# A change to a kernel

A Trainium2 kernel in raw Bass for eight cores. Each change is traced through the code before it is run; then its result is given, and at the end why.

## The inputs

From the reference program:

~~~python
D_MODEL = 1024
BATCH = 1
SEQ = 512
DEPTH = 1
MEM_LEN = 256
MLA_HEADS = 8
MLA_Q_RANK = 256
MLA_KV_RANK = 128
MLA_NOPE = 64
MLA_ROPE = 32
MLA_V = 64
ROPE_THETA = 10000.0
SB_HEADS = 8
SB_HEAD_DIM = 64
X_HEADS = 4
X_HEAD_DIM = 128
D_FF = -(-8 * D_MODEL // (3 * 256)) * 256
Q_BLOCK = 128
EPS = 1e-6
SB_WIDTH = SB_HEADS * SB_HEAD_DIM
IN_SPLITS = (MLA_Q_RANK, MLA_KV_RANK, MLA_ROPE, SB_WIDTH, SB_WIDTH, SB_WIDTH, D_MODEL, D_MODEL)
D_IN = MLA_Q_RANK + MLA_KV_RANK + MLA_ROPE + 3 * SB_WIDTH + 2 * D_MODEL
kernel_name = "hybrid_mla_stickbreaking_gated_block"
_drawn_inputs = setup_inputs
def setup_inputs(seed: int = 0) -> dict:
    key = jax.random.key(seed)
    ks = jax.random.split(key, 24)
    def w(k, shape, fan_in):
        return jax.random.normal(k, shape, jnp.float32) * (fan_in ** -0.5)
    def gain(k, shape):
        return 1.0 + 0.01 * jax.random.normal(k, shape, jnp.float32)
    L = DEPTH
    return {
        "x": jax.random.normal(ks[0], (BATCH, SEQ, D_MODEL), jnp.float32),
        "mem": jax.random.normal(ks[1], (BATCH, MEM_LEN, D_MODEL), jnp.float32),
        "positions": jnp.broadcast_to(jnp.arange(SEQ, dtype=jnp.int32)[None, :], (BATCH, SEQ)),
        "g_mix": gain(ks[2], (L, D_MODEL)),
        "w_in": w(ks[3], (L, D_MODEL, D_IN), D_MODEL),
        "b_gate": 0.01 * jax.random.normal(ks[4], (L, 2, D_MODEL), jnp.float32),
        "g_q_lat": gain(ks[5], (L, MLA_Q_RANK)),
        "w_uq": w(ks[6], (L, MLA_Q_RANK, MLA_HEADS * (MLA_NOPE + MLA_ROPE)), MLA_Q_RANK),
        "g_kv_lat": gain(ks[7], (L, MLA_KV_RANK)),
        "w_ukv": w(ks[8], (L, MLA_KV_RANK, MLA_HEADS * (MLA_NOPE + MLA_V)), MLA_KV_RANK),
        "w_a_proj": w(ks[9], (L, MLA_HEADS * MLA_V, D_MODEL), MLA_HEADS * MLA_V),
        "w_b_proj": w(ks[10], (L, SB_WIDTH, D_MODEL), SB_WIDTH),
        "w_o": w(ks[11], (L, D_MODEL, D_MODEL), D_MODEL),
        "g_x": gain(ks[12], (L, D_MODEL)),
        "g_mem": gain(ks[13], (L, D_MODEL)),
        "w_xq": w(ks[14], (L, D_MODEL, X_HEADS * X_HEAD_DIM), D_MODEL),
        "w_xkv": w(ks[15], (L, D_MODEL, 2 * X_HEADS * X_HEAD_DIM), D_MODEL),
        "w_xo": w(ks[16], (L, X_HEADS * X_HEAD_DIM, D_MODEL), X_HEADS * X_HEAD_DIM),
        "g_ffn": gain(ks[17], (L, D_MODEL)),
        "w_gate": w(ks[18], (L, D_MODEL, D_FF), D_MODEL),
        "w_up": w(ks[19], (L, D_MODEL, D_FF), D_MODEL),
        "w_down": w(ks[20], (L, D_FF, D_MODEL), D_FF),
        "g_final": gain(ks[21], (D_MODEL,)),
    }
def setup_inputs(seed=0):
    import zlib
    import numpy as np
    out = dict(_drawn_inputs(seed))
    spreads = {}
    factors = {'g_mix': 8.0,
     'b_gate': 8.0,
     'g_q_lat': 8.0,
     'g_kv_lat': 8.0,
     'g_x': 8.0,
     'g_mem': 8.0,
     'g_ffn': 8.0,
     'g_final': 5.482}
    for name, (base, spread) in spreads.items():
        noise = np.random.default_rng([zlib.crc32(name.encode()), seed]).standard_normal(out[name].shape)
        drawn = base * np.exp(spread * noise) if base else spread * noise
        out[name] = __import__('jax').numpy.asarray(drawn.astype(out[name].dtype))
    for name, factor in factors.items():
        out[name] = (out[name] * factor).astype(out[name].dtype)
    return out
~~~

## The kernel

This version passes the check below. Parts that the changes do not touch are left out, as marked.

~~~python
from contextlib import ExitStack
import concourse.bass as bass
import numpy as np
from concourse import mybir
from concourse.alu_op_type import AluOpType as ALU
F32 = mybir.dt.float32
F32R = mybir.dt.float32r
I32 = mybir.dt.int32
ACT = mybir.ActivationFunctionType
AX_X = mybir.AxisListType.X
CORES = 8
P = 128
S = 512
OWN = S // CORES
D = 1024
KD = D // P
NT = S // P
MEM = 256
NH, NOPE, ROPE, DV = 8, 64, 32, 64
QK = NOPE + ROPE
QR, KVR = 256, 128
SBD = 64
PAIRS = NH // 2
XH, XD = 4, 128
FF = 2816
FB = 512
NFB = -(-FF // FB)
FN = [min(FB, FF - b * FB) for b in range(NFB)]
EPS = 1e-6
MLA_SCALE = QK ** -0.5
SB_SCALE = SBD ** -0.5
X_SCALE = XD ** -0.5
NEG = -1.0e30
HALF_PI = float(np.pi / 2)
KB = 1024
C_CQ, C_CKV, C_SBQ = 0, QR, QR + KVR + ROPE
C_SBK, C_SBV = C_SBQ + 512, C_SBQ + 1024
C_G = C_SBV + 512
VC = (KVR + ROPE + 512) // 2
VREST = VC - KVR - ROPE
R_MIX, R_X, R_MEM, R_FFN, R_FINAL, R_Q = 0, 8, 16, 24, 32, 40
R_FREQ, R_QI, R_KI, R_POS, R_FIRST, R_KV, R_END = 42, 74, 75, 79, 84, 85, 86
UNITS = ([("va", 4 * VC)] * 2 + [("cq", KD * QR), ("sbk", 2048)] + [("vb", 4 * VC)] * 2 + [("sbq", 2048)] * 2
# ... lines 44 to 47 left out
    2, 3, 4, 6, 8, 13, 18, 19, 20, 22, 24, 25, 29, 31, 32, 34, 56, 67)
U_G = (9, 14)
OFFS = [0]
for _name, _cols in UNITS:
    OFFS.append(OFFS[-1] + P * _cols)
SPLIT = (0, 1, U_SBK1, U_VB, U_VB + 1, U_SBK2, U_XK, U_XV, U_XK2, U_XV2)
PIECES = (4, 4, 2, 1, 1, 2, 1, 2, 1, 1)
WARM = 10
X_CHUNKS = ((0, 1), (1, 2), (2, 3), (3, 4), (4, 6), (6, 8))
X_CHUNK = [c for c, (k0, k1) in enumerate(X_CHUNKS) for _ in range(k0, k1)]
V_PIECES = (((0, 1), (1, 2), (2, 3), (3, 4)), ((0, 2), (2, 4)))
HI_SLOT = (0, 1, 0, 1, 0, 0, 0, 0, 0, 0)
RING, S_X, S_M, S_ROWS, S_SCORES, S_EARLY, S_KEYS, S_HIGH, S_HI, SLOTS = 7, 7, 8, 9, (10, 11), (12, 13), (15, 16), 18, 19, 20
SLOT = [S_M, 1, 6, S_M, 4, 0, 3, 5, 2, S_M, S_X, 6, 4, S_HIGH, 0, 3, 1, S_M, 6, 5, 4, 2, S_X, 16, 0, 3, 15, 1, 11, 6, 10, 13, 12, 5, 4, 2, S_ROWS, 17]
SLOT += [16, 14, 0, 15, 11, 1, 6, 3, 10, S_HI, 13, 5, 2, 12, 14, 16, 0, 15, S_ROWS, 10, 6, 3, 2, 17, 1, 0, 16, S_ROWS, 10]
TURN = [SLOT[:u + 1].count(SLOT[u]) for u in range(U_END)]
def build(nc, x, xo, mem, small, bias, ukv, stream, out):
    with ExitStack() as ctx:
        arena0 = 16512
        at = [arena0]
        def sb_at(name, shape, dt, off):
            size = int(np.prod(shape[1:])) * 4
            assert off + size <= 229344, (name, off, size)
            return nc.alloc_sbuf_tensor_at(name, shape, dt, offset=off)
        def sb(name, shape, dt=F32):
            off = at[0]
            at[0] += (int(np.prod(shape[1:])) * 4 + 31) // 32 * 32
            return sb_at(name, shape, dt, off)
        def region(size):
            off = at[0]
            at[0] += size
            return off
        def sem(name):
            return ctx.enter_context(nc.semaphore(name))
        par = sb("par", [P, R_END])
        pos_f = sb("pos_f", [P, NT + 1])
        both_sides = sb_at("both_sides", [P, 2, OWN], F32, at[0])
        sums0 = at[0]
        ang, turns, sin_t, cos_t = (sb(n, [P, NT + 1, ROPE]) for n in ("ang", "turns", "sin_t", "cos_t"))
        ident, ones = sb("ident", [P, P]), sb("ones", [P, P])
        tri_r, ones_r = (sb_at(n, [P, P], F32R, at[0] + P * 4 * i) for i, n in enumerate(("tri_r", "ones_r")))
        neg_tri, neg_ones = sb("neg_tri", [P, P]), sb("neg_ones", [P, P])
# ... lines 90 to 93 left out
        stat = sb("stat", [P, 16])
        stat_x = sb("stat_x", [P, 16])
        key_rel = sb("key_rel", [P, NT])
        xo_t = sb("xo_t", [P, KD, OWN])
        slot_x = at[0]
        x2_t, x3_t, gain_end, h_x = (sb(n, [P, KD, OWN]) for n in ("x2_t", "x3_t", "gain_end", "h_x"))
        slot_m = at[0]
        m_a, m_t = sb("m_a", [P, S]), sb("m_t", [P, KD, OWN])
# ... lines 102 to 105 left out
        sq = sb("sq", [P, KD, OWN])
        gain_row = sb_at("gain_row", [P, S], F32, slot_x + 6 * KB)
        y_t = sb_at("y_t", [P, S], F32, at[0])
        h_own = sb("h_own", [P, KD, OWN])
# ... lines 110 to 174 left out
        ps = [ctx.enter_context(nc.psum_tensor(f"ps{b}", [P, S], F32)) for b in range(8)]
# ... lines 176 to 181 left out
        dve_step, act_step = sem("dve_step"), sem("act_step")
        unit_done, stat_mm, rs_ok = sem("unit_done"), sem("stat_mm"), sem("rs_ok")
# ... lines 184 to 197 left out
        z_mm, z_ok, l_ok, sp_ok, sums_ok, w_mm, a_ok, pvb_mm, ob_ok = map(
            sem, ("z_mm", "z_ok", "l_ok", "sp_ok", "sums_ok", "w_mm", "a_ok", "pvb_mm", "ob_ok"))
        mem_stat, mn_ok, mem_hi_ok, mem_lo_ok, xv_ok, xk_ok = map(sem, ("mem_stat", "mn_ok", "mem_hi_ok", "mem_lo_ok", "xv_ok", "xk_ok"))
        tri_ok, sp_hi_ok, sp_lo_ok, after_hi_ok, after_lo_ok = map(sem, ("tri_ok", "sp_hi_ok", "sp_lo_ok", "after_hi_ok", "after_lo_ok"))
# ... lines 202 to 207 left out
        f_row_ok, f_mm, f_exp_ok, f_ok = map(sem, ("f_row_ok", "f_mm", "f_exp_ok", "f_ok"))
        sides_ok, gain_ok, gain_mm, gain_row_ok = map(sem, ("sides_ok", "gain_ok", "gain_mm", "gain_row_ok"))
        sq4_ok, end_mm, y_ok = map(sem, ("sq4_ok", "end_mm", "y_ok"))
        def fl(ap):
            return ap.bitcast(F32)
        def cut(b, n, a=0):
            return ps[b][:, a:a + n * OWN].rearrange("p (k n) -> p k n", k=n)
        def halves_of(b, n, r=slice(0, P)):
            return ps[b][r, 0:n * P].rearrange("p (k i n) -> p k n i", k=n, i=2)
        def gate_up(b):
            return ps[3 + b % 2][:, 0:2 * FN[b] * OWN // P].rearrange("p (k i n) -> p k i n", i=2, n=OWN)
        def half_of(h):
            return slice(h // 2 * OWN, (h // 2 + 1) * OWN)
        def gain(row, n):
            return par[:, row:row + n].unsqueeze(2).to_broadcast([P, n, OWN])
        def tok(t):
            return slice(t * P, (t + 1) * P)
        class Steps:
            def __init__(self, eng, s):
                self.eng, self.sem, self.n = eng, s, 0
            def link(self, ins):
                ins.then_inc(self.sem, 1)
                self.n += 1
                self.eng.wait_ge(self.sem, self.n)
        def arrived(eng, u):
            eng.wait_ge(raw_in[SLOT[u]], 16 * TURN[u])
        def split_count(s, piece=0):
            return sum(PIECES[:s]) + piece + 1
        block = ctx.enter_context(nc.Block())
        @block.sync
        def _(sp_q):
            def unit(u):
                if SLOT[u] in SLOT[:u]:
                    sp_q.wait_ge(unit_done, max(v for v in range(u) if SLOT[v] == SLOT[u]) + 1)
                elif SLOT[u] == S_HIGH:
                    sp_q.wait_ge(unit_done, U_VB + 1)
                elif SLOT[u] in S_KEYS:
                    sp_q.wait_ge(unit_done, U_SBK2 + 1)
                elif SLOT[u] in S_SCORES:
                    sp_q.wait_ge(s_min_ok, PAIRS)
                elif SLOT[u] in S_EARLY:
                    sp_q.wait_ge(uv_mm, 1)
                    sp_q.wait_ge(z_ok, NT)
                elif SLOT[u] == S_ROWS:
                    sp_q.wait_ge(w_mm, NT)
                elif SLOT[u] == S_HI:
                    sp_q.wait_ge(unit_done, U_XV2 + 1)
                elif SLOT[u] > S_X:
                    sp_q.wait_ge(pvb_mm, 2)
                c = UNITS[u][1]
                if u == U_END - 1:
                    for i, done in enumerate((last_in, raw_in[SLOT[u]])):
                        part = stream[OFFS[u] + i * P * c // 2:OFFS[u] + (i + 1) * P * c // 2]
                        sp_q.dma_start(w_raw[SLOT[u]][:, i * c // 2:(i + 1) * c // 2], part.rearrange("(p c) -> p c", p=P)).then_inc(done, 16)
                    return
                sp_q.dma_start(w_raw[SLOT[u]][:, 0:c], stream[OFFS[u]:OFFS[u + 1]].rearrange("(p c) -> p c", p=P)).then_inc(raw_in[SLOT[u]], 16)
            def x_chunk(c):
                k0, k1 = X_CHUNKS[c]
                sp_q.dma_start(x_t[:, k0:k1, :], x[P * k0 * S:P * k1 * S].rearrange("(p k n) -> p k n", p=P, n=S)).then_inc(x_in[c], 16)
            def va_piece(s, p):
                k0, k1 = V_PIECES[s][p]
                done = va_in[s][p] if p < len(va_in[s]) else raw_in[SLOT[s]]
                sp_q.dma_start(w_raw[SLOT[s]][:, k0 * VC:k1 * VC],
                               stream[OFFS[s] + P * k0 * VC:OFFS[s] + P * k1 * VC].rearrange("(p c) -> p c", p=P)).then_inc(done, 16)
            for k in range(4):
                x_chunk(k)
                va_piece(0, k)
            for n in range(2):
                x_chunk(4 + n)
                va_piece(1, n)
            sp_q.dma_start(xo_t[:, :, :], xo).then_inc(xo_in, 16)
            unit(U_SBK1)
            unit(U_CQ)
            for u in range(U_VB, U_END):
                unit(u)
                if u == U_SBQ:
                    sp_q.dma_start(w_kv[:, :], ukv).then_inc(ukv_in, 16)
                    sp_q.dma_start(mem_t[:, :, :], mem).then_inc(mem_in, 16)
            for i in range(2):
                sp_q.wait_ge(y_ok, i + 1)
                sp_q.dma_start(out[:, i * 256:(i + 1) * 256], y_t[:, i * 256:(i + 1) * 256]).then_inc(y_out, 16)
            sp_q.wait_ge(y_out, 32)
        @block.tensor
        def _(pe):
            def three(acc, l_hi, l_lo, r_hi, r_lo, start, stop):
                pe.matmul(acc, l_hi, r_hi, start=start, stop=False)
                pe.matmul(acc, l_hi, r_lo, start=False, stop=False)
                return pe.matmul(acc, l_lo, r_hi, start=False, stop=stop)
            def by_depth(u, acts, bank, n, k_first=0, kts=4, start=True, stop=True):
                arrived(pe, u)
                w = w_raw[SLOT[u]]
                for kk in range(kts):
                    half = slice(kk % 2 * OWN, (kk % 2 + 1) * OWN)
                    last = pe.matmul(ps[bank][half, 0:n], acts[:, k_first + kk, :], w[:, kk * n:(kk + 1) * n],
                                     start=start and kk < 2, stop=stop and kk >= kts - 2)
                last.then_inc(unit_done, 1)
            def pair(u, acts, bank):
                by_depth(u, acts, bank, S, 0, 4, True, False)
                by_depth(u + 1, acts, bank, S, 4, 4, False, True)
            def by_columns(u, acts, bank, k_first, start, stop, n=S):
                arrived(pe, u)
                w = w_raw[SLOT[u]]
                kts = 2048 // (2 * n)
                for kk in range(kts):
                    for i in range(2):
                        c = (2 * kk + i) * n
                        last = pe.matmul(ps[bank][i * OWN:(i + 1) * OWN, 0:n], acts[:, k_first + kk, :], w[:, c:c + n],
                                         start=start and kk == 0, stop=stop and kk == kts - 1)
                last.then_inc(unit_done, 1)
            def quarter(u, acts, bank, k_first, part, start, stop):
                arrived(pe, u)
                w = w_raw[SLOT[u]]
                for kk in range(2):
                    for i in range(2):
                        c = (2 * kk + i) * S + part * 256
                        last = pe.matmul(ps[bank][i * OWN:(i + 1) * OWN, 0:256], acts[:, k_first + kk, :], w[:, c:c + 256],
                                         start=start and kk == 0, stop=stop and kk == 1)
                return last
            def two_units(u, acts, ready, banks, k_first, start, between):
                pe.wait_ge(*ready(0))
                quarter(u, acts, banks[0], k_first, 0, start, False)
                pe.wait_ge(*ready(1))
                quarter(u + 1, acts, banks[0], k_first + 2, 0, False, True).then_inc(left_mm, 1)
                quarter(u, acts, banks[1], k_first, 1, start, False).then_inc(unit_done, 1)
                between()
                quarter(u + 1, acts, banks[1], k_first + 2, 1, False, True).then_inc(unit_done, 1)
            def row_sums(bank, n):
                pe.wait_ge(sq_sum_ok, n)
                for half in range(2):
                    last = pe.matmul(ps[bank][half * OWN:(half + 1) * OWN, 0:1], sq_sum[:, :], ones[:, 0:1], start=True, stop=True)
                last.then_inc(stat_mm, 1)
            def statistic(bank, c, squares, n):
                for half in range(2):
                    for k in range(n):
                        last = pe.matmul(ps[bank][half * OWN:(half + 1) * OWN, c:c + 1], squares[:, k, :], ones[:, 0:1],
                                         start=k == 0, stop=k == n - 1)
                last.then_inc(stat_mm, 1)
            def flip(bank, row, n):
                for k in range(n):
                    last = pe.transpose(ps[bank][:, tok(k)], row[:, tok(k)], ident[:, :])
                return last
# ... lines 349 to 362 left out
            def ones_products(n):
                for _ in range(n):
                    pe.matmul(ps[0][:, 0:P], ones[:, :], ones[:, :], start=True, stop=True)
# ... lines 366 to 379 left out
            def sb_keys(s, m, bank):
                u = SPLIT[s]
                pe.wait_ge(lo_ok, split_count(s, m))
                for k in range(KD):
                    c = slice((m * KD + k) * P, (m * KD + k + 1) * P)
                    last = three(ps[bank][:, :], w_hi[HI_SLOT[s]][:, c], w_lo[SLOT[u]][:, c], h_hi[:, k, :], h_lo[:, k, :],
                                 k == 0, k == KD - 1)
                last.then_inc(unit_done if m else sbk_mm, 1)
            sb_keys(2, 0, 4)
            row_sums(6, 1)
            pe.wait_ge(h_own_ok, 1)
            pe.wait_ge(rs_ok, 1)
            by_depth(U_CQ, h_own, 7, QR, 0, KD)
            sb_keys(2, 1, 5)
# ... lines 394 to 396 left out
            pe.wait_ge(sq_q_ok, 1)
            pe.wait_ge(rs_ok, 2)
            statistic(6, 9, sq_q, 2)
            values(4, False)
            pe.wait_ge(sbk_ok, 1)
            pair(U_SBQ, h_own, 4)
            def mem_keys(s, bank, first=0, steps=2 * KD):
                u = SPLIT[s]
                pe.wait_ge(lo_ok, split_count(s))
                for n in range(first, first + steps):
                    h, k = n // KD, n % KD
                    c = slice((h * KD + k) * P, (h * KD + k + 1) * P)
                    last = three(ps[bank][:, h * MEM:(h + 1) * MEM], w_hi[HI_SLOT[s]][:, c], w_lo[SLOT[u]][:, c],
                                 mem_hi[:, k, :], mem_lo[:, k, :], k == 0, k == KD - 1)
                if first + steps == 2 * KD:
                    last.then_inc(unit_done, 1)
            def mem_values(s, bank, first=0, steps=2 * KD):
                u = SPLIT[s]
                for n in range(first, first + steps):
                    t, k = n // KD, n % KD
                    if t == 0:
                        pe.wait_ge(lo_ok, split_count(s, k * PIECES[s] // KD))
                    c = slice(k * 256, (k + 1) * 256)
                    last = three(ps[bank][:, t * 256:(t + 1) * 256], mem_hi[:, k, tok(t)], mem_lo[:, k, tok(t)],
                                 w_hi[HI_SLOT[s]][:, c], w_lo[SLOT[u]][:, c], k == 0, k == KD - 1)
                if first + steps == 2 * KD:
                    last.then_inc(unit_done, 1)
            pe.wait_ge(cq_t_ok, 1)
            pe.wait_ge(rs_ok, 4)
            pe.wait_ge(sbk_ok, 2)
            arrived(pe, U_UQ)
# ... lines 428 to 467 left out
            pe.wait_ge(cn_t_ok, 1)
            pe.wait_ge(rs_ok, 5)
            pe.wait_ge(q_rope_ok, 1)
            for i in range(PAIRS):
# ... lines 472 to 490 left out
            for t in (3, 2, 1, 0):
                for i in range(PAIRS):
                    last = pe.matmul(ps[t][:, tok(i)], sbk[:, i, tok(t)], sbq_diag[:, i, :], start=i == 0, stop=True, skip_group_check=True)
                last.then_inc(z_mm, 1)
            pe.wait_ge(o_lat_ok, 1)
            for i in range(PAIRS):
# ... lines 497 to 502 left out
            def add_product(t, w, hi, lo):
                pe.matmul(ps[t][:, :], w[:, :], hi, start=False, stop=True, skip_group_check=True)
                return pe.matmul(ps[t][:, :], w[:, :], lo, start=False, stop=True, skip_group_check=True)
# ... lines 506 to 515 left out
            def flip_part(n, i, bank):
                pe.wait_ge(row_ok, 2 * n + i - 1)
                for k in range(2):
                    last = pe.transpose(ps[bank][:, tok(k)], act_row[0][:, tok(2 * i + k)], ident[:, :])
                last.then_inc(comb_mm, 1)
            pe.wait_ge(xk_ok, 1)
            def values_product(n, t, pairs):
                for i in pairs:
                    bank = 6 if i < 2 else 3
                    last = pe.matmul(ps[bank][:, tok(i % 2)], sbv[:, t, tok(i)], stick[:, t, tok(i)],
                                     start=n == 0 and i % 2 == 0, stop=True, skip_group_check=True)
                return last
            pe.wait_ge(a_ok, 1)
            values_product(0, 3, range(PAIRS))
# ... lines 530 to 553 left out
            by_columns(U_XQ + 1, h_x, 4, 4, False, True, 256)
            row_sums(7, 2)
            mem_values(9, 3, 3, 2)
            pe.wait_ge(xq_row_ok, 1)
            flip(6, act_row[1], 2).then_inc(xq_mm, 1)
            mem_values(9, 3, 5, 2)
            pe.wait_ge(xq_ok, 1)
            pe.wait_ge(xk_ok, 2)
            for h in (0, 2, 1, 3):
                last = pe.matmul(ps[2][half_of(h), h % 2 * MEM:(h % 2 + 1) * MEM], xq_t[:, h, :], xk[:, h, :], start=True, stop=True)
            last.then_inc(xs_mm, 1)
            mem_values(9, 3, 7, 7)
            pe.wait_ge(xp_ok, 2)
            for h in range(2):
                for j in range(2):
                    last = pe.transpose(ps[0][:, tok(2 * h + j)], xp[:, h, tok(j)], ident[:, :])
            last.then_inc(xt_mm, 1)
            mem_values(9, 3, 14, 2)
            pe.wait_ge(xp_t_ok, 1)
            for g, bank in enumerate((1, 4)):
                pe.wait_ge(xv_ok, g + 1)
                for h in (2 * g, 2 * g + 1):
                    for j in range(2):
                        last = pe.matmul(ps[bank][:, h % 2 * OWN:(h % 2 + 1) * OWN], xv[:, j, tok(h)], xp_t[:, 2 * (h % 2) + j, half_of(h)],
                                         start=j == 0, stop=j == 1)
                last.then_inc(xpv_mm, 1)
            two_units(U_XO, xout_t, lambda j: (xout_ok, j + 1), (5, 6), 0, True, lambda: flip_part(3, 0, 7))
            def turn(b):
                pe.wait_ge(f_row_ok, b + 1)
                if b >= 2:
                    pe.wait_ge(f_ok, b - 1)
                flip(3 + b % 2, act_row[b % 2], FN[b] // P).then_inc(f_mm, 1)
            for b in range(NFB):
                kts = 1024 // FN[b]
                for j in range(KD // kts):
                    pe.wait_ge(h_f_ok, (j * kts + kts - 1) // 4 + 1)
                    by_columns(U_F + 4 * b + j, h_f, b % 2, j * kts, j == 0, (j + 1) * kts == KD, FN[b])
                    if b + j == 0:
                        flip_part(3, 1, 2)
                    if b == 0 and j == 3:
                        row_sums(3, 3)
                    if b and j == 0:
                        turn(b - 1)
                    if b == 1 and j == 1:
                        pe.wait_ge(x3_ok, 2)
                        for part in range(2):
                            for k in range(2):
                                t = 4 * part + 2 * k
                                pe.matmul(ps[5 + part][:, tok(k)], x3_t[:, t:t + 2, :], ident[:, :], start=k == 0, stop=True,
                                          is_transpose=True, skip_group_check=True)
                        pe.wait_ge(gain_ok, 1)
                        for k in range(4):
                            last = pe.transpose(ps[7][:, tok(k)], gain_end[:, 2 * k:2 * k + 2, :], ident[:, :])
                        last.then_inc(gain_mm, 1)
            def onto_rows(u, part, first, kk, side, c, stop):
                return pe.matmul(ps[5 + part][side * OWN:(side + 1) * OWN, 0:256], f_t[:, first + kk, :], w_raw[SLOT[u]][:, c:c + 256],
                                 start=False, stop=stop, skip_group_check=True)
            for j in range(U_END - U_DN - 2):
                u = U_DN + j
                if j == 2:
                    turn(NFB - 1)
                pe.wait_ge(f_ok, j // 2 + 1)
                arrived(pe, u)
                for part in range(2):
                    for kk in range(2):
                        for side in range(2):
                            last = onto_rows(u, part, 2 * j, kk, side, (2 * kk + side) * S + part * 256, False)
                last.then_inc(unit_done, 1)
            pe.wait_ge(f_ok, NFB)
            arrived(pe, U_END - 2)
            for part, u in enumerate((U_END - 2, U_END - 1)):
                for kk in range(4):
                    if part == 1 and kk == 0:
                        pe.wait_ge(last_in, 16)
                    if part == 1 and kk == 2:
                        arrived(pe, u)
                    for side in range(2):
                        last = onto_rows(u, part, FF // P - 4, kk, side, (2 * kk + side) * 256, kk == 3)
                last.then_inc(unit_done, 1)
            pe.wait_ge(sides_ok, 1)
            for i in range(2):
                pe.wait_ge(sq4_ok, i + 1)
                last = pe.matmul(ps[1][:, 0:1], both_sides[:, :, :], stat_x[:, 6 + i:7 + i], start=i == 0, stop=i == 1)
            last.then_inc(end_mm, 1)
        @block.scalar
        def _(act):
            steps = Steps(act, act_step)
            def inv_rms(dst, src, size):
                steps.link(act.activation(dst, src, ACT.Ln, scale=1.0 / size, bias=eps_c[0:dst.shape[0], :]))
                act.activation(dst, dst, ACT.Exp, scale=-0.5).then_inc(rs_ok, 1)
                steps.rs += 1
                act.wait_ge(rs_ok, steps.rs)
            steps.rs = 0
            def split_hi(s, piece=0):
                u = SPLIT[s]
                if s < 2 and piece < V_PIECES[s][-1][0]:
                    act.wait_ge(va_in[s][[k0 <= piece < k1 for k0, k1 in V_PIECES[s]].index(True)], 16)
                else:
                    arrived(act, u)
                if HI_SLOT[s] in HI_SLOT[:s]:
                    act.wait_ge(unit_done, max(SPLIT[n] for n in range(s) if HI_SLOT[n] == HI_SLOT[s]) + 1)
                c = UNITS[u][1] // PIECES[s]
                part = slice(piece * c, (piece + 1) * c)
                act.activation(w_hi[HI_SLOT[s]][:, part], w_raw[SLOT[u]][:, part], ACT.Copy).then_inc(hi_ok, 1)
            act.dma_start(par[:, :], small).then_inc(small_in, 16)
            act.dma_start(b_gate[:, :, :], bias).then_inc(bias_in, 16)
# ... lines 660 to 704 left out
            def rest_out(t):
                act.activation(sbv[:, t, VREST:S], ps[t][:, 0:VC], ACT.Copy, scale=rs_tok[:, t:t + 1]).then_inc(sbv_b_ok, 1)
# ... lines 707 to 715 left out
            def gate_exp(g):
                act.wait_ge(g_ok, g + 1)
                act.activation(sig[:, g, :], sig[:, g, :], ACT.Exp, scale=-1.0).then_inc(g_exp_ok, 1)
# ... lines 719 to 727 left out
            def keys_out(u, n, bank):
                act.wait_ge(unit_done, u + 1)
                act.activation(xk[:, 2 * n:2 * n + 2, :], ps[bank][:, :].rearrange("p (h n) -> p h n", h=2), ACT.Copy).then_inc(xk_ok, 1)
            def values_out(u, n, bank):
                act.wait_ge(unit_done, u + 1)
                act.activation(xv[:, :, 256 * n:256 * (n + 1)], ps[bank][:, :].rearrange("p (t n) -> p t n", t=2), ACT.Copy).then_inc(xv_ok, 1)
            act.wait_ge(mn_ok, 1)
            act.wait_ge(unit_done, SLOT.index(S_HIGH) + 1)
            act.activation(mem_hi[:, :, :], mem_t[:, :, :], ACT.Copy).then_inc(mem_hi_ok, 1)
            split_hi(6)
# ... lines 738 to 750 left out
            def soft_hi(n):
                act.wait_ge(sp_ok, n + 1)
                act.activation(sp_hi[3 - n][:, :], sp[:, 3 - n, :], ACT.Copy).then_inc(sp_hi_ok, 1)
            def sums_hi(n):
                act.wait_ge(sums_ok, n + 1)
                act.activation(after_hi[n][:, :], sp_after[n][:, :], ACT.Copy).then_inc(after_hi_ok, 1)
# ... lines 757 to 767 left out
            def row_out(i, bank):
                act.activation(act_row[0][:, i * 256:(i + 1) * 256], ps[bank][:, 0:256], ACT.Copy).then_inc(row_ok, 1)
            def rows_out(left, u, banks):
                act.wait_ge(left_mm, left)
                row_out(0, banks[0])
                act.wait_ge(unit_done, u + 1)
                row_out(1, banks[1])
# ... lines 775 to 778 left out
            def square(i, src, ready, done):
                act.wait_ge(ready, i + 1)
                act.activation(sq[:, 4 * i:4 * i + 4, :], src[:, 4 * i:4 * i + 4, :], ACT.Square).then_inc(done, 1)
            def squares(src, ready, done):
                square(0, src, ready, done)
                square(1, src, ready, done)
# ... lines 785 to 796 left out
            for h in range(2):
                act.activation(xp[:, h, :], ps[2][:, h * MEM:(h + 1) * MEM], ACT.Exp,
                               bias=stat_x[:, 4 + h:5 + h], scale=rs_xs[:, :], accum_out=stat_x[:, 8 + h:9 + h]).then_inc(xe_ok, 1)
            act.wait_ge(xt_mm, 1)
            act.activation(xp_t[:, :, :], ps[0][:, :].rearrange("p (k n) -> p k n", k=4), ACT.Copy).then_inc(xp_t_ok, 1)
# ... lines 802 to 806 left out
            def hidden_exp(b):
                n = FN[b] // P
                act.wait_ge(f_mm, b + 1)
                if b >= 2:
                    act.wait_ge(f_ok, b - 1)
                act.activation(f_e[b % 2][:, 0:n, :], gate_up(b)[:, :, 0, :], ACT.Exp, scale=-1.0).then_inc(f_exp_ok, 1)
# ... lines 813 to 818 left out
            for i in range(2):
                act.wait_ge(unit_done, U_END - 1 + i)
                act.activation(act_row[0][:, i * 256:(i + 1) * 256], ps[5 + i][:, 0:256], ACT.Square,
                               accum_out=stat_x[:, 6 + i:7 + i]).then_inc(sq4_ok, 1)
            act.wait_ge(end_mm, 1)
            inv_rms(rs_end[:, :], ps[1][:, 0:1], D)
        @block.gpsimd
        def _(pool):
            steps = Steps(pool, pool_step)
            steps.link(pool.memset(ident[:, :], 0.0))
            steps.link(pool.affine_select(out=ident[:, :], in_=ident[:, :], compare_op=ALU.not_equal, fill=1.0, base=0,
                                          pattern=[[-1, P]], channel_multiplier=1))
            pool.memset(consts[:, 0:1], EPS)
            pool.memset(consts[:, 1:2], HALF_PI)
            pool.memset(consts[:, 2:3], 1.0)
            pool.memset(neg_ones[:, :], -1.0)
            steps.link(pool.memset(neg_tri[:, :], -1.0))
            pool.affine_select(out=neg_tri[:, :], in_=neg_tri[:, :], compare_op=ALU.is_ge, fill=0.0, base=0,
                               pattern=[[-1, P]], channel_multiplier=1).then_inc(pool_const, 1)
            pool.memset(q_diag[:, :, :], 0.0).then_inc(zero_ok, 1)
            pool.memset(sbq_diag[:, :, :], 0.0).then_inc(zero_ok, 1)
            pool.wait_ge(mem_in, 16)
            steps.link(pool.tensor_tensor(mem_sum[:, :], mem_t[:, 0, :], mem_t[:, 0, :], ALU.mult))
            for k in range(1, KD):
                steps.link(pool.tensor_tensor(mem_sq[:, :], mem_t[:, k, :], mem_t[:, k, :], ALU.mult))
                last = pool.tensor_tensor(mem_sum[:, :], mem_sum[:, :], mem_sq[:, :], ALU.add)
                if k < KD - 1:
                    steps.link(last)
            last.then_inc(memsq_ok, 1)
            pool.iota(mask_mla[:, :], [[1, S]], 0, 0, allow_small_or_imprecise_dtypes=True)
            steps.link(pool.iota(mask_sb[:, :, :], [[0, NT], [1, OWN]], 0, 0, allow_small_or_imprecise_dtypes=True))
            pool.wait_ge(small_in, 16)
            steps.link(pool.tensor_scalar(key_rel[:, :], par[:, R_KI:R_KI + NT], par[:, R_FIRST:R_FIRST + 1], None, ALU.subtract))
            pool.tensor_scalar(mask_mla[:, :], mask_mla[:, :], par[:, R_QI:R_QI + 1], NEG, ALU.is_gt, ALU.mult).then_inc(masks_ok, 1)
            for t in range(NT):
                pool.tensor_scalar(mask_sb[:, t, :], mask_sb[:, t, :], key_rel[:, t:t + 1], NEG, ALU.is_le, ALU.mult).then_inc(masks_ok, 1)
        @block.vector
        def _(dve):
            steps = Steps(dve, dve_step)
            def split_lo(s, piece=0):
                u = SPLIT[s]
                c = UNITS[u][1] // PIECES[s]
                part = slice(piece * c, (piece + 1) * c)
                dve.wait_ge(hi_ok, split_count(s, piece))
                dve.tensor_tensor(w_lo[SLOT[u]][:, part], w_raw[SLOT[u]][:, part], fl(w_hi[HI_SLOT[s]][:, part]), ALU.subtract).then_inc(lo_ok, 1)
            dve.memset(ones[:, :], 1.0).then_inc(warm_ok, 1)
            dve.wait_ge(small_in, 16)
            def square_sum(k):
                return dve.tensor_tensor(x_sq[:, 0, :], x_sq[:, 0, :], x_sq[:, k, :], ALU.add)
# ... lines 868 to 881 left out
            dve.wait_ge(xo_in, 16)
            dve.tensor_tensor(h_own[:, :, :], xo_t[:, :, :], gain(R_MIX, KD), ALU.mult).then_inc(h_own_ok, 1)
            def add_squares(ready, n):
                dve.wait_ge(ready, n)
                dve.reduce_sum(sq_sum[:, :], sq[:, :, :].rearrange("p k n -> p n k"), AX_X).then_inc(sq_sum_ok, 1)
            dve.wait_ge(rs_ok, 1)
            dve.wait_ge(unit_done, 2)
            for t in range(NT):
# ... lines 890 to 907 left out
            def gate_row(g):
                dve.wait_ge(unit_done, U_G[g] + 4)
                dve.wait_ge(bias_ok, g + 1)
                dve.scalar_tensor_tensor(out=sig[:, g, :], in0=ps[4 + g][:, :], scalar=rs_own[:, :], in1=sig[:, g, :],
                                         op0=ALU.mult, op1=ALU.add).then_inc(g_ok, 1)
            dve.wait_ge(cq_mm, 1)
            dve.reduce_sum(cq_sum[:, :, :], halves_of(7, 2), AX_X).then_inc(cq_sum_ok, 1)
            dve.wait_ge(cq_sum_ok, 1)
            dve.tensor_tensor(cq_t[:, :, :], cq_sum[:, :, :], gain(R_Q, 2), ALU.mult).then_inc(cq_t_ok, 1)
            split_lo(4)
            def rope(out, tmp, src, trig):
                h = ROPE // 2
                dve.tensor_tensor(tmp(0, h), src(h, ROPE), trig(sin_t, 0, h), ALU.mult)
                dve.tensor_tensor(tmp(h, ROPE), src(0, h), trig(sin_t, h, ROPE), ALU.mult)
                steps.link(dve.tensor_tensor(out, src(0, ROPE), trig(cos_t, 0, ROPE), ALU.mult))
                return dve.tensor_tensor(out, out, tmp(0, ROPE), ALU.add)
# ... lines 924 to 928 left out
            dve.tensor_copy(kr[:, :, :, :], kr_one[:, :, :].unsqueeze(2).to_broadcast([P, NT, PAIRS, ROPE])).then_inc(kr_ok, 1)
            dve.wait_ge(rs_ok, 3)
            for t in range(NT):
                dve.tensor_scalar(cn[:, t, :], c_raw[:, t, 0:KVR], rs_c[:, t:t + 1], None, ALU.mult).then_inc(cn_ok, 1)
            dve.tensor_scalar(rs_z[:, :], rs_tok[:, :], SB_SCALE, None, ALU.mult).then_inc(rs_z_ok, 1)
            dve.wait_ge(unit_done, U_SBQ + 2)
            dve.tensor_scalar(dve_row[1][:, :], ps[4][:, :], rs_own[:, :], None, ALU.mult).then_inc(sbq_row_ok, 1)
            dve.wait_ge(rs_ok, 4)
            dve.wait_ge(unit_done, U_UQ + 1)
            steps.link(dve.tensor_scalar(dve_row[2][:, 0:NH * ROPE], ps[6][:, 0:NH * ROPE], rs_q[:, :], None, ALU.mult))
# ... lines 939 to 941 left out
            def diagonal(dst, bank, done):
                for half in range(2):
                    r = slice(half * OWN, (half + 1) * OWN)
                    dve.reduce_sum(dst[r, :, r], halves_of(bank, PAIRS, r), AX_X).then_inc(done, 1)
# ... lines 946 to 957 left out
            def sigmoid(g):
                half = sig[:, g, :]
                dve.wait_ge(g_exp_ok, g + 1)
                steps.link(dve.tensor_scalar(half, half, 1.0, None, ALU.add))
                steps.link(dve.reciprocal(half, half))
            dve.wait_ge(rs_ok, 5)
            for k in range(KD):
                last = dve.scalar_tensor_tensor(out=mem_t[:, k, :], in0=mem_t[:, k, :], scalar=par[:, R_MEM + k:R_MEM + k + 1],
# ... lines 966 to 986 left out
            for n, t in enumerate((3, 2, 1, 0)):
                if n == 2:
                    split_lo(7, 1)
                dve.wait_ge(z_mm, n + 1)
                z = ps[t][:, :].rearrange("p (h n) -> p h n", h=NH)
                dve.scalar_tensor_tensor(out=z, in0=z, scalar=rs_z[:, t:t + 1],
                                         in1=mask_sb[:, t:t + 1, :].to_broadcast([P, NH, OWN]), op0=ALU.mult, op1=ALU.add).then_inc(z_ok, 1)
            def softplus(n):
                t = 3 - n
                dve.wait_ge(l_ok, n + 1)
                dve.scalar_tensor_tensor(out=sp[:, t, :], in0=ps[t][:, :], scalar=0.0, in1=stick[:, t, :],
                                         op0=ALU.max, op1=ALU.add).then_inc(sp_ok, 1)
                if n in (1, 2):
                    dve.wait_ge(sp_ok, n + 1)
                    if n == 2:
                        dve.wait_ge(sums_ok, 1)
                    earlier = sp[:, 3, :] if n == 1 else sp_after[0][:, :]
                    dve.tensor_tensor(sp_after[n - 1][:, :], sp[:, t, :], earlier, ALU.add).then_inc(sums_ok, 1)
            def soft_lo(n):
                t = 3 - n
                dve.wait_ge(sp_hi_ok, n + 1)
                if n < 3:
                    dve.wait_ge(sums_ok, max(n, 1))
                dve.tensor_tensor(sp_lo[:, t, :], sp[:, t, :], fl(sp_hi[t][:, :]), ALU.subtract).then_inc(sp_lo_ok, 1)
            def sums_lo(n):
                dve.wait_ge(after_hi_ok, n + 1)
                dve.wait_ge(sums_ok, 2)
                dve.tensor_tensor(after_lo[n][:, :], sp_after[n][:, :], fl(after_hi[n][:, :]), ALU.subtract).then_inc(after_lo_ok, 1)
# ... lines 1015 to 1028 left out
            def halves(n):
                for i in range(2):
                    dve.wait_ge(comb_mm, 2 * n + i - 1)
                    yield i, slice(4 * i, 4 * i + 4)
# ... lines 1033 to 1055 left out
            def residual(n, new, old, banks, added, h, row, done=None):
                for i, f in halves(n):
                    dve.tensor_tensor(new[:, f, :], cut(banks[i], 4), old[:, f, :], ALU.add).then_inc(added, 1)
                    dve.wait_ge(added, i + 1)
                    ins = dve.tensor_tensor(h[:, f, :], new[:, f, :], gain(row + 4 * i, 4), ALU.mult)
                    if done:
                        ins.then_inc(done, 1)
                return ins
            residual(2, x2_t, xo_t, (0, 1), x2_ok, h_x, R_X, h_x_ok)
            dve.wait_ge(stat_mm, 2)
            add_squares(sq2_ok, 2)
            dve.wait_ge(xq_mm, 1)
            dve.tensor_copy(xq_t[:, :, :], cut(6, XH)).then_inc(xq_ok, 1)
            dve.wait_ge(rs_ok, 6)
            steps.link(dve.tensor_scalar(rs_xs[:, :], rs_x[:, :], X_SCALE, None, ALU.mult))
            dve.wait_ge(xs_mm, 1)
            steps.link(dve.reduce_max(stat_x[:, 0:2], ps[2][:, :].rearrange("p (h n) -> p h n", h=2), AX_X))
            dve.tensor_scalar(stat_x[:, 4:6], stat_x[:, 0:2], rs_xs[:, :], -1.0, ALU.mult, ALU.mult).then_inc(xmax_ok, 1)
            dve.wait_ge(xe_ok, 2)
            steps.link(dve.reciprocal(stat_x[:, 12:14], stat_x[:, 8:10]))
            for h in range(2):
                dve.tensor_scalar(xp[:, h, :], xp[:, h, :], stat_x[:, 12 + h:13 + h], None, ALU.mult).then_inc(xp_ok, 1)
            for g, bank in enumerate((1, 4)):
                dve.wait_ge(xpv_mm, g + 1)
                dve.tensor_copy(xout_t[:, 2 * g:2 * g + 2, :], cut(bank, 2)).then_inc(xout_ok, 1)
            residual(3, x3_t, x2_t, (7, 2), x3_ok, h_f, R_FFN, h_f_ok)
            dve.wait_ge(stat_mm, 4)
            add_squares(sq3_ok, 2)
            dve.tensor_copy(gain_end[:, :, :], gain(R_FINAL, KD)).then_inc(gain_ok, 1)
            dve.tensor_tensor(both_sides[:, :, :], ident[:, 0:OWN].unsqueeze(1).to_broadcast([P, 2, OWN]),
                              ident[:, OWN:P].unsqueeze(1).to_broadcast([P, 2, OWN]), ALU.add).then_inc(sides_ok, 1)
            for b in range(NFB):
                n = FN[b] // P
                e, s = f_e[b % 2][:, 0:n, :], f_s[b % 2][:, 0:n, :]
                dve.wait_ge(f_exp_ok, b + 1)
                steps.link(dve.tensor_scalar(s, e, 1.0, None, ALU.add))
                steps.link(dve.reciprocal(s, s))
                steps.link(dve.tensor_tensor(s, gate_up(b)[:, :, 0, :], s, ALU.mult))
                dve.tensor_tensor(f_t[:, 4 * b:4 * b + n, :], gate_up(b)[:, :, 1, :], s, ALU.mult).then_inc(f_ok, 1)
                if b == 1:
                    dve.wait_ge(gain_mm, 1)
                    dve.tensor_copy(gain_row[:, :], ps[7][:, :]).then_inc(gain_row_ok, 1)
            dve.wait_ge(gain_row_ok, 1)
            dve.wait_ge(rs_ok, 8)
            for i in range(2):
                c = slice(i * 256, (i + 1) * 256)
                dve.scalar_tensor_tensor(out=y_t[:, c], in0=ps[5 + i][:, 0:256], scalar=rs_end[:, :], in1=gain_row[:, c],
                                         op0=ALU.mult, op1=ALU.mult).then_inc(y_ok, 1)
def kernel(x, mem, positions, g_mix, w_in, b_gate, g_q_lat, w_uq, g_kv_lat, w_ukv, w_a_proj, w_b_proj, w_o, g_x, g_mem,
           w_xq, w_xkv, w_xo, g_ffn, w_gate, w_up, w_down, g_final):
    import numpy as _np
    import concourse.bacc as _bacc
    from concourse import mybir as _mybir
    from concourse.bass_utils import run_bass_kernel_spmd as _run
# ... lines 1110 to 1113 left out
    def rows(w):
        return w.reshape(-1, P, w.shape[1]).transpose(1, 0, 2)
    def by_k(w, per):
        r = rows(w)
        return [r[:, k:k + per, :].reshape(P, -1) for k in range(0, r.shape[1], per)]
    def by_tile(w):
        r = rows(w).reshape(P, KD, -1, P).transpose(0, 2, 1, 3)
        return [r[:, m:m + 2].reshape(P, -1) for m in range(0, r.shape[1], 2)]
    def blocks(w, n=S):
        return [w[:, c:c + n] for c in range(0, w.shape[1], n)]
    def by_sides(w):
        tiles = blocks(w, P)
        return by_k(cat(tiles[0::2] + tiles[1::2], 1), 2048 // w.shape[1])
    v_cols = cat([w_in[:, C_CKV:C_SBQ], w_in[:, C_SBV:C_G]], 1)
    uq = w_uq.reshape(QR, NH, QK)
# ... lines 1129 to 1144 left out
    def feature_rows(a):
        return _np.ascontiguousarray(a.T.reshape(-1, P, a.shape[0]).transpose(1, 0, 2))
# ... lines 1147 to 1164 left out
    args = [nc.dram_tensor(n, a.shape, _mybir.dt.from_np(a.dtype), kind="ExternalInput").ap() for n, a in in_maps[0].items()]
    args.append(nc.dram_tensor("y", (P, S), _mybir.dt.float32, kind="ExternalOutput").ap())
# ... lines 1167 to 1170 left out
~~~

## The check

Each version is built for the chip and then run in the instruction-level simulator with its race detector on. The run must end, and the outputs must be finite and agree with the reference within bounds. A version can fail by a data race, a semaphore race, a deadlock, NaN or inf, wrong values, a read of memory that it has not written, or a refusal by the build. The simulator fills memory that was never written with NaN and refuses most reads of bytes that still belong to an earlier tile.

## Change 1, to the kernel above

~~~diff
--- before.py
+++ after.py
@@ -57,9 +57,9 @@
 X_CHUNK = [c for c, (k0, k1) in enumerate(X_CHUNKS) for _ in range(k0, k1)]
 V_PIECES = (((0, 1), (1, 2), (2, 3), (3, 4)), ((0, 2), (2, 4)))
 HI_SLOT = (0, 1, 0, 1, 0, 0, 0, 0, 0, 0)
-RING, S_X, S_M, S_ROWS, S_SCORES, S_EARLY, S_KEYS, S_HIGH, S_HI, SLOTS = 7, 7, 8, 9, (10, 11), (12, 13), (15, 16), 18, 19, 20
-SLOT = [S_M, 1, 6, S_M, 4, 0, 3, 5, 2, S_M, S_X, 6, 4, S_HIGH, 0, 3, 1, S_M, 6, 5, 4, 2, S_X, 16, 0, 3, 15, 1, 11, 6, 10, 13, 12, 5, 4, 2, S_ROWS, 17]
-SLOT += [16, 14, 0, 15, 11, 1, 6, 3, 10, S_HI, 13, 5, 2, 12, 14, 16, 0, 15, S_ROWS, 10, 6, 3, 2, 17, 1, 0, 16, S_ROWS, 10]
+RING, S_X, S_M, S_ROWS, S_SCORES, S_EARLY, S_KEYS1, S_H, S_HIGH, S_HI, SLOTS = 7, 7, 8, 9, (10, 11), 12, 13, (15, 16), 18, 19, 20
+SLOT = [S_M, S_X, 0, 1, 2, S_M, 3, S_X, 0, 4, 1, 5, S_HIGH, 2, 6, S_M, S_X, 4, 1, 0, 5, 3, 15, 6, S_X, 4, 2, 10, 1, 11, 16, S_KEYS1, 12, 0, 5, 3]
+SLOT += [S_ROWS, 14, 6, 15, 17, 2, 10, 11, 16, 1, 4, S_KEYS1, 12, 0, 3, 14, 6, 15, 2, 10, 16, 4, S_KEYS1, 0, 3, 12, 2, 10, 16, S_KEYS1, 3]
 TURN = [SLOT[:u + 1].count(SLOT[u]) for u in range(U_END)]
 def build(nc, x, xo, mem, small, bias, ukv, stream, out):
     with ExitStack() as ctx:
@@ -241,13 +241,15 @@
                     sp_q.wait_ge(unit_done, max(v for v in range(u) if SLOT[v] == SLOT[u]) + 1)
                 elif SLOT[u] == S_HIGH:
                     sp_q.wait_ge(unit_done, U_VB + 1)
-                elif SLOT[u] in S_KEYS:
+                elif SLOT[u] in S_H:
                     sp_q.wait_ge(unit_done, U_SBK2 + 1)
                 elif SLOT[u] in S_SCORES:
                     sp_q.wait_ge(s_min_ok, PAIRS)
-                elif SLOT[u] in S_EARLY:
+                elif SLOT[u] == S_EARLY:
                     sp_q.wait_ge(uv_mm, 1)
                     sp_q.wait_ge(z_ok, NT)
+                elif SLOT[u] == S_KEYS1:
+                    sp_q.wait_ge(z_mm, NT)
                 elif SLOT[u] == S_ROWS:
                     sp_q.wait_ge(w_mm, NT)
                 elif SLOT[u] == S_HI:
@@ -563,6 +565,10 @@
                 last = pe.matmul(ps[2][half_of(h), h % 2 * MEM:(h % 2 + 1) * MEM], xq_t[:, h, :], xk[:, h, :], start=True, stop=True)
             last.then_inc(xs_mm, 1)
             mem_values(9, 3, 7, 7)
+            pe.wait_ge(gain_ok, 1)
+            for k in range(4):
+                last = pe.transpose(ps[7][:, tok(k)], gain_end[:, 2 * k:2 * k + 2, :], ident[:, :])
+            last.then_inc(gain_mm, 1)
             pe.wait_ge(xp_ok, 2)
             for h in range(2):
                 for j in range(2):
@@ -577,6 +583,7 @@
                         last = pe.matmul(ps[bank][:, h % 2 * OWN:(h % 2 + 1) * OWN], xv[:, j, tok(h)], xp_t[:, 2 * (h % 2) + j, half_of(h)],
                                          start=j == 0, stop=j == 1)
                 last.then_inc(xpv_mm, 1)
+            pe.wait_ge(gain_row_ok, 1)
             two_units(U_XO, xout_t, lambda j: (xout_ok, j + 1), (5, 6), 0, True, lambda: flip_part(3, 0, 7))
             def turn(b):
                 pe.wait_ge(f_row_ok, b + 1)
@@ -601,10 +608,6 @@
                                 t = 4 * part + 2 * k
                                 pe.matmul(ps[5 + part][:, tok(k)], x3_t[:, t:t + 2, :], ident[:, :], start=k == 0, stop=True,
                                           is_transpose=True, skip_group_check=True)
-                        pe.wait_ge(gain_ok, 1)
-                        for k in range(4):
-                            last = pe.transpose(ps[7][:, tok(k)], gain_end[:, 2 * k:2 * k + 2, :], ident[:, :])
-                        last.then_inc(gain_mm, 1)
             def onto_rows(u, part, first, kk, side, c, stop):
                 return pe.matmul(ps[5 + part][side * OWN:(side + 1) * OWN, 0:256], f_t[:, first + kk, :], w_raw[SLOT[u]][:, c:c + 256],
                                  start=False, stop=stop, skip_group_check=True)
@@ -619,6 +622,10 @@
                         for side in range(2):
                             last = onto_rows(u, part, 2 * j, kk, side, (2 * kk + side) * S + part * 256, False)
                 last.then_inc(unit_done, 1)
+            def both_sums(i):
+                pe.wait_ge(sides_ok, 1)
+                pe.wait_ge(sq4_ok, i + 1)
+                return pe.matmul(ps[1][:, 0:1], both_sides[:, :, :], stat_x[:, 6 + i:7 + i], start=i == 0, stop=i == 1)
             pe.wait_ge(f_ok, NFB)
             arrived(pe, U_END - 2)
             for part, u in enumerate((U_END - 2, U_END - 1)):
@@ -626,15 +633,12 @@
                     if part == 1 and kk == 0:
                         pe.wait_ge(last_in, 16)
                     if part == 1 and kk == 2:
+                        both_sums(0)
                         arrived(pe, u)
                     for side in range(2):
                         last = onto_rows(u, part, FF // P - 4, kk, side, (2 * kk + side) * 256, kk == 3)
                 last.then_inc(unit_done, 1)
-            pe.wait_ge(sides_ok, 1)
-            for i in range(2):
-                pe.wait_ge(sq4_ok, i + 1)
-                last = pe.matmul(ps[1][:, 0:1], both_sides[:, :, :], stat_x[:, 6 + i:7 + i], start=i == 0, stop=i == 1)
-            last.then_inc(end_mm, 1)
+            both_sums(1).then_inc(end_mm, 1)
         @block.scalar
         def _(act):
             steps = Steps(act, act_step)
@@ -1066,6 +1070,7 @@
             add_squares(sq2_ok, 2)
             dve.wait_ge(xq_mm, 1)
             dve.tensor_copy(xq_t[:, :, :], cut(6, XH)).then_inc(xq_ok, 1)
+            dve.tensor_copy(gain_end[:, :, :], gain(R_FINAL, KD)).then_inc(gain_ok, 1)
             dve.wait_ge(rs_ok, 6)
             steps.link(dve.tensor_scalar(rs_xs[:, :], rs_x[:, :], X_SCALE, None, ALU.mult))
             dve.wait_ge(xs_mm, 1)
@@ -1075,13 +1080,14 @@
             steps.link(dve.reciprocal(stat_x[:, 12:14], stat_x[:, 8:10]))
             for h in range(2):
                 dve.tensor_scalar(xp[:, h, :], xp[:, h, :], stat_x[:, 12 + h:13 + h], None, ALU.mult).then_inc(xp_ok, 1)
+            dve.wait_ge(gain_mm, 1)
+            dve.tensor_copy(gain_row[:, :], ps[7][:, :]).then_inc(gain_row_ok, 1)
             for g, bank in enumerate((1, 4)):
                 dve.wait_ge(xpv_mm, g + 1)
                 dve.tensor_copy(xout_t[:, 2 * g:2 * g + 2, :], cut(bank, 2)).then_inc(xout_ok, 1)
             residual(3, x3_t, x2_t, (7, 2), x3_ok, h_f, R_FFN, h_f_ok)
             dve.wait_ge(stat_mm, 4)
             add_squares(sq3_ok, 2)
-            dve.tensor_copy(gain_end[:, :, :], gain(R_FINAL, KD)).then_inc(gain_ok, 1)
             dve.tensor_tensor(both_sides[:, :, :], ident[:, 0:OWN].unsqueeze(1).to_broadcast([P, 2, OWN]),
                               ident[:, OWN:P].unsqueeze(1).to_broadcast([P, 2, OWN]), ALU.add).then_inc(sides_ok, 1)
             for b in range(NFB):
@@ -1092,9 +1098,6 @@
                 steps.link(dve.reciprocal(s, s))
                 steps.link(dve.tensor_tensor(s, gate_up(b)[:, :, 0, :], s, ALU.mult))
                 dve.tensor_tensor(f_t[:, 4 * b:4 * b + n, :], gate_up(b)[:, :, 1, :], s, ALU.mult).then_inc(f_ok, 1)
-                if b == 1:
-                    dve.wait_ge(gain_mm, 1)
-                    dve.tensor_copy(gain_row[:, :], ps[7][:, :]).then_inc(gain_row_ok, 1)
             dve.wait_ge(gain_row_ok, 1)
             dve.wait_ge(rs_ok, 8)
             for i in range(2):
~~~

### Trace

1. Hunks in diff order.
   - Constants: `S_KEYS` is renamed `S_H` = (15, 16). `S_EARLY` becomes slot 12 and `S_KEYS1` slot 13. `SLOT` is rewritten, and with it `TURN`, `raw_in`, `w_raw`, `w_lo`.
   - `unit`: the waits before the first use of slots 15/16, 12 and 13.
   - TensorE: the four `gain_end` transposes into `ps[7]` move to after `mem_values(9, 3, 7, 7)`, with `gain_ok` and `gain_mm`. A `gain_row_ok` wait goes before `two_units(U_XO, ...)`. The old block at `b == 1 and j == 1` goes.
   - TensorE tail: `both_sums(i)` into `ps[1][:, 0:1]`, i = 0 now inside the last unit.
   - VectorE: the `gain_end` copy moves to after `xq_ok`, and the `gain_row` copy to after `xp_ok`.

2. Length of `SLOT`: the first list has 36 entries (0 to 35), the second 31 (36 to 66), together 67. `U_END` is 67: `U_F`=34, five blocks of four units and one of two give 56, and eleven down units give 67. Unit 66 is in slot 3 and unit 65 in slot 13. No index is missing.

3. First trips of the load queue: unit 0 is in slot 8, unit 1 in slot 7, unit 3 in slot 1, unit 2 in slot 0 and unit 4 in slot 2, none repeated, so no wait. Unit 5 (slot 8) waits `unit_done` ≥ 1, unit 7 (slot 7) ≥ 2, unit 8 (slot 0) ≥ 3. Unit 1's last piece increments `raw_in[7]` by 16, and `TURN[1]` is 1. Unit 7 then waits for 32, unit 16 for 48 and unit 24 for 64. Every wait matches its own load.

4. Middle and last trips: unit 45 (slot 1) waits for unit 28, unit 47 (slot 13) for unit 31, unit 57 (slot 4) for unit 46. Unit 65 waits for unit 58, and unit 66 (slot 3) for unit 60. Each awaited unit is earlier in both queues, so reuse makes no cycle. For unit 66 the first half raises `last_in` and the second `raw_in[3]`, one increment per turn.

5. Can a special wait block a unit that it depends on? Unit 27 (slot 10) waits `s_min_ok`, from the attention scores, while units 25 to 28 are the later output projection. Unit 31 waits `z_mm` ≥ 4, from the score products in the printed loop `for t in (3, 2, 1, 0)`. Unit 32 waits `uv_mm` and `z_ok`; unit 36 waits `w_mm`; unit 37 waits `pvb_mm`. None of these signals consumes the waiting unit or one behind it.

6. Slot 13 now starts after `z_mm` alone instead of `uv_mm` and `z_ok`. What lies there before? The aliasing lines are left out. The name points to keys, and `sbk` is read by the z products whose last one increments `z_mm`; matmuls complete in program order by the Trainium skill (TensorE). Nothing printed contradicts that wait. Which early buffers share slots 4, 7, 12 and 13 otherwise is also left out.

7. `SLOT.index(S_HIGH) + 1` in the scalar block becomes 13, for unit 12, which now occupies slot 18. The load of slot 18 still waits `U_VB + 1`. The `mem_hi` write follows the actual last user of the slot.

8. Slot 7 holds `x2_t`, `x3_t`, `gain_end` and `h_x`, if `w_raw[7]` is at `slot_x`. Its last unit is now 24 instead of 22. `x2_t` is first written by `residual(2, ...)`, after `comb_mm`, whose transposes follow units 25 to 27. Unit 24's products precede them, since `unit_done` counts units in order. The memory is free by then.

9. `gain_row` sits at `slot_x + 6 * KB`, and each of the four buffers is 8·64·4 = 2048 bytes, so it is exactly `h_x`. Does the earlier copy destroy `h_x` before its reads end? The printed reader is `by_columns(U_XQ + 1, h_x, ...)`, ahead of the transposes that raise `gain_mm`. VectorE runs `dve.wait_ge(gain_mm, 1)` before the copy. TensorE order closes it.

10. `gain_end` is written after `xq_ok` and raises `gain_ok`; the transposes wait for that. They write `ps[7]`, all 512 fp32 columns, one bank. `gain_row` reads it after `gain_mm`, and TensorE waits `gain_row_ok` before `two_units`, whose `between` runs `flip_part(3, 0, 7)`. The later reuse of bank 7 is ordered.

11. Cycle check: `gain_ok` needs `xq_mm`, raised earlier on TensorE. TensorE raises `gain_mm` before it waits `xp_ok`. VectorE waits `gain_mm` after `xp_ok` and before `xout_ok`, and `gain_row_ok` comes before the copies that `two_units` needs. No wait points backwards.

12. Earlier occupant of `ps[7]`: `row_sums(7, 2)` writes column 0, and ScalarE's `inv_rms` for `rs_x` presumably reads it, ending in `rs_ok` 6. `gain_ok` is raised before VectorE waits `rs_ok` 6. Does anything order the ScalarE read before the new transposes? Formerly the next write of bank 7 came after `xp_ok`, hence after `rs_ok` 6. Now TensorE has only `xq_row_ok`, `xq_ok`, `xk_ok` 2 and `gain_ok`, besides the `lo_ok` waits inside `mem_values`. If ScalarE does `inv_rms` before the `xq_row_ok` copy or before the second `keys_out`, the read is finished, because `steps.link` waits for the Ln. If both come first, the read is unordered and the Trainium skill (PSUM) calls a same-bank overlap a collision. The ScalarE lines there are left out, so the question stays open.

13. Tail: unit 65's increment makes `unit_done` 66 = `U_END - 1`, so ScalarE squares `ps[5]` and raises `sq4_ok` to 1 while TensorE works on `ps[6]`. `both_sums(0)` waits `sides_ok` and `sq4_ok` ≥ 1, then writes bank 1 with `start=True`. Bank 1's last user, block 5, was evacuated before `f_ok` = `NFB`. No `ps[1]` write intervenes before `both_sums(1)` with `start=False, stop=True`. By the PSUM rules of the Trainium skill, starts in other banks do not clear these bits, so the sum is kept. `end_mm` follows the second product.

14. Operands: the transposes, copies and one-column product are the same instructions moved, so shapes and engines are unchanged. The removed VectorE `b == 1` block took only the `gain_mm` wait and its own copy; the write of `y_t` still follows `gain_row_ok`.

15. Weighing: slot turns, the `gain_row` alias, the `ps[7]` handover and the split final sum all close. The riskiest new access is the transpose into `ps[7]` against ScalarE's read of the row sums. The lines that TensorE waits behind, `pe.wait_ge(xq_row_ok, 1)` and `pe.wait_ge(xk_ok, 2)`, close it only if ScalarE issues `inv_rms` before one of their signals. The unseen aliasing of slot 13 is the second risk. No printed line shows a failure; the forecast is a pass, with a data race as the main alternative.

Verdict before the run: it passes the check (chance of passing: 62 in 100).

### Result

The version failed with a data race.

~~~text
PsumBankConflict: PSUM bank conflict (core 0): PE WRITE(ps7) and the earlier Activation READ(ps7) both use PSUM bank 7, partitions 0-31, and nothing orders them: the earlier instruction is Activation instruction #116 and engine PE is only synchronized with Activation instructions through #115.
Prior Instruction I-1843 : ACT Activation wait:S[stat_mm]>=4 out=[dt.float32@rs_x_65_set:[[1, 128], [1, 1]]] in=[dt.float32@ps7_set:[[512, 128], [1, 1]], dt.float32@consts_62_set:[[4, 128], [1, 1]], 0.0009765625, 0] func=ActivationFunctionType.Ln  update:S[act_step]++1
Current Instruction I-1253 :  PE Matmult wait:S[gain_ok]>=1 out=[dt.float32@ps7_set:[[512, 128], [1, 128]]] in=[dt.float32@ident_56_set:[[128, 128], [1, 128]], dt.float32@gain_end_78_set:[[512, 128], [1, 128]]] start_tensor_calc=True stop_tensor_calc=True is_transpose=True tile_size=(128, 128) tile_position=(0, 0) 
~~~

## Trying a fix

Step 12 found this: ScalarE instruction #116, the Ln into `rs_x`, reads `ps7`, while TensorE's transpose knows ScalarE only through #115. `pe.wait_ge(rs_ok, 6)`, the count VectorE awaits before using `rs_x`, supplies the missing order, since `inv_rms` waits for Ln before Exp.

~~~diff
--- before.py
+++ after.py
@@ -567,4 +567,5 @@
             mem_values(9, 3, 7, 7)
             pe.wait_ge(gain_ok, 1)
+            pe.wait_ge(rs_ok, 6)
             for k in range(4):
                 last = pe.transpose(ps[7][:, tok(k)], gain_end[:, 2 * k:2 * k + 2, :], ident[:, :])
~~~

The wait puts the Ln before all four transposes. It should close no cycle: the `stat_mm` it needs is raised earlier on TensorE, and `xp_ok`, the next TensorE wait, already depends on `rs_ok` 6. No count changes, since every `rs_ok` increment comes from ScalarE in order. What remains is a fault hidden later, in the late slot reuse, the left-out aliases or the split final sum; a pass is clearly more likely. Chance of passing: 85 in 100.

The patched version passed the check.

The pass confirms that the added wait orders the `Ln` before the transposes and that no second fault showed; the patched version was not run on a chip. It cures the fault and keeps the early transposes, giving up their overlap with `inv_rms`, the `Exp` included. Placing them after `pe.wait_ge(xp_ok, 2)` would also order them. That every `rs_ok` increment comes from ScalarE in order rests partly on left-out lines.

## Why change 1 failed

The PSUM rule cited in step 12 decides: a TensorE write and a ScalarE read of one bank and quadrant must be ordered. Before the change `pe.wait_ge(xp_ok, 2)` gave that order through VectorE. Overlap on the chip raises `PSUM_COLLISION` and can return wrong data; a transpose that lands first also overwrites the sums. A chip is exposed to that harm; whether the two meet in time there is not run.

The trace in hindsight. Step 12 named the right pair and the waits TensorE had passed, then left the question open. Step 15 turned an ordering that nobody had shown into a pass, counting on a favourable ScalarE order that no printed line gave. Step 15 also lists "the `ps[7]` handover" among the things that close, which is false: step 10 had shown only the side after the transposes, and the side before them was the open question.

The printed code gave strong evidence. The old place lay after `xp_ok`, which VectorE raises only past `dve.wait_ge(rs_ok, 6)`; the new place is before `pe.wait_ge(xp_ok, 2)`, and `gain_ok` is raised before the `rs_ok` wait. The move drops the printed chain and adds none.

Step 11 checked only for cycles. Step 6 is unproved rather than false: slot 13 formerly belonged to `S_EARLY`, and the safety of its weaker wait was argued largely from a name. No run reports a fault there, and the patched version passed with the same slot list.

To carry over. When a write into a PSUM bank moves ahead of a wait, find the last read or write by each other engine in the same bank and quadrants, and name the semaphore that is raised by that access, or by a later compute instruction or a drain of its engine, and that the writer still waits for, directly or by a chain of them through other engines; where none can be named and no draining barrier of both engines stands between, count the access as unordered.
